# A change to a kernel

A Trainium2 kernel in raw Bass. Each change is traced through the code before it is run; then its result is given, and at the end why.

## The inputs

From the reference program:

~~~python
D_MODEL = 1024
BATCH = 1
SEQ = 256
DEPTH = 1
D_MIX = 2 * D_MODEL
ATTN_WIDTH = D_MIX // 2
SB_HEAD_DIM = 64
SB_HEADS = ATTN_WIDTH // SB_HEAD_DIM
SB_BLOCK = 128
SSD_WIDTH = D_MIX - ATTN_WIDTH
SSD_HEAD_DIM = 64
SSD_HEADS = SSD_WIDTH // SSD_HEAD_DIM
SSD_GROUPS = 2
SSD_STATE = 128
SSD_CONV_K = 4
SSD_CHUNK = 128
SSD_CONV_CH = SSD_WIDTH + 2 * SSD_GROUPS * SSD_STATE
IN_SPLITS = (ATTN_WIDTH, ATTN_WIDTH, ATTN_WIDTH, SSD_WIDTH, SSD_WIDTH,
             SSD_GROUPS * SSD_STATE, SSD_GROUPS * SSD_STATE, SSD_HEADS)
D_IN = sum(IN_SPLITS)
MEM_LEN = 256
XA_HEADS = 4
XA_HEAD_DIM = D_MODEL // XA_HEADS
D_FF = 2816
EPS = 1e-6
D_CONV = 512
CONV_GROUPS = 8
CONV_WIDTH = 3
HG_HEADS = 4
HG_KD = 128
HG_VD = 128
D_HG = HG_HEADS * HG_KD
D_MIX_2 = D_CONV + D_HG
D_IN_2 = 3 * D_CONV + 4 * D_HG
CHUNK = 32
PEER_HEADS = 8
N_KEYS = 128
N_EXPERTS = N_KEYS * N_KEYS
D_QUERY = 256
HALF_Q = D_QUERY // 2
PEER_TOPK = 16
TOKEN_BLOCK = 128
_drawn_inputs = setup_inputs
def setup_inputs(seed=0):
    out = dict(first_inputs(seed))
    for name, value in second_inputs(seed + 1).items():
        if name != "x":
            out[name + "_2"] = value
    return out
def setup_inputs(seed=0):
    import zlib
    import numpy as np
    out = dict(_drawn_inputs(seed))
    spreads = {}
    factors = {'ffn1_post_g': 3.427,
     'conv_b': 2.771,
     'ssd_norm_g': 3.692,
     'attn_norm_g': 3.743,
     'mix_post_g': 2.876,
     'xa_pre_g': 3.299,
     'xa_post_g': 3.294,
     'ffn2_pre_g': 11.729,
     'ffn2_post_g': 20.773,
     'norm_mix_2': 3.147,
     'conv_gain_2': 45.72,
     'hg_lb_logits_2': 8.0,
     'hg_gain_2': 22.562,
     'norm_ffn_2': 31.027,
     'norm_f_2': 7.709}
    for name, (base, spread) in spreads.items():
        noise = np.random.default_rng([zlib.crc32(name.encode()), seed]).standard_normal(out[name].shape)
        drawn = base * np.exp(spread * noise) if base else spread * noise
        out[name] = __import__('jax').numpy.asarray(drawn.astype(out[name].dtype))
    for name, factor in factors.items():
        out[name] = (out[name] * factor).astype(out[name].dtype)
    return out
~~~

## The kernel

This version passes the check below. Parts that the changes do not touch are left out, as marked.

~~~python
from contextlib import ExitStack
import numpy as np
import concourse.bass as bass
from concourse import mybir
F32 = mybir.dt.float32
F32R = mybir.dt.float32r
U32 = mybir.dt.uint32
BF16 = mybir.dt.bfloat16
F16 = mybir.dt.float16
ACT = mybir.ActivationFunctionType
ALU = mybir.AluOpType
AX_X = mybir.AxisListType.X
P = 128
# ... lines 14 to 19 left out
FFN_KT = D_FF // P
# ... lines 21 to 25 left out
STREAM = [
    ("ffn1_up", 44), ("ffn1_down", 22), ("kv0", 4), ("w_in", 44), ("kv1", 4), ("w_out", 16), ("kv2", 4),
    ("xa_q", 8), ("kv3", 4), ("xa_o", 8), ("ffn2_up", 44), ("ffn2_down", 22), ("w_in_2", 28),
# ... lines 29 to 50 left out
HG_CHUNK = 32
# ... lines 52 to 57 left out
        self.engine, self.semaphore, self.count = engine, semaphore, 0
# ... lines 59 to 68 left out
def at(static, dyn=None, scale=1):
    return static if dyn is None else dyn * scale + static
def build(nc, stream, w_dt, cols, small_row, rows, x, mem, keys, out):
# ... lines 72 to 75 left out
    def sem(name):
        return ctx.enter_context(nc.semaphore(name))
    PS = ctx.enter_context(nc.psum_tensor("ps", [P, 4096], F32))
    PAIR = [PS[:, 0:1024], PS[:, 1024:2048]]
    ACC = PS[:, 2048:4096].rearrange("p (t n) -> p t n", t=TT)
# ... lines 81 to 90 left out
    IDENT = sb("ident", [P, P], 64)
    H = sb("h", [P, TT, D], 65)
    XN = sb("xn", [P, TT, D], 73)
# ... lines 94 to 100 left out
    HTH = sb("hT_high", [P, FFN_KT, SEQ], 113, F32R)
    HTL = sb("hT_low", [P, FFN_KT, SEQ], 135, F32R)
# ... lines 103 to 110 left out
    BEFORE = sb("before", [P, P], 95.5)
# ... lines 112 to 182 left out
    GE = sb("expert_w", [P, EXPERT_BLOCKS, SEQ], 79)
    WTH = sb("expert_w_high", [P, 4, SEQ], 48, F32R)
    WTL = sb("expert_w_low", [P, 4, SEQ], 52, F32R)
    LAST_GAIN = sb("last_gain", [P, D], 56)
    RESULT = sb("result", [P, TT, D], 0)
    LAST_EPS = sb("last_eps", [P, 1], 60)
    WDT = sb("w_dt_sb", [P, KT * 16], 201)
    WDTH = sb("w_dt_high", [P, KT * 16], 201.5, F32R)
    WDTL = sb("w_dt_low", [P, KT * 16], 202, F32R)
    SS = sb("ssd_small", [P, 16, 32], 202.5)
    FUTURE = sb("future", [P, P], 204.5)
    FUTURE_R = sb("future_r", [P, P], 205, F32R)
    IDENT_R = sb("ident_r", [P, P], 64.5, F32R)
    CV = sb("conv_out", [P, 12, SEQ], 157)
    XSN = sb("xs_tokens", [P, TT, D], 169)
    AU = sb("adt_upto", [P, 16, P], 113)
    LM = sb("decay", [P, 16, P], 101)
    XD = sb("xs_dt", [P, TT, D], 193)
    XDD = sb("xs_dt_decay", [P, D], 73)
    ST = sb("state", [P, D], 77)
    YS = sb("ssd_out", [P, TT, D], 157)
    BN = sb("b_tokens", [P, 2, P], 121)
    CBM = sb("cb_masked", [P, TT, 2, P], 122)
    YTH = sb("ssd_outT_high", [P, KT, SEQ], 165, F32R)
    YTL = sb("ssd_outT_low", [P, KT, SEQ], 157, F32R)
    ATH = sb("attention_outT_high", [P, KT, SEQ], 113, F32R)
    ATL = sb("attention_outT_low", [P, KT, SEQ], 125, F32R)
    def mixer_dst(n, dyn):
        return R[:, n, :] if dyn is None else R[:, bass.ds(dyn + n, 1), :].rearrange("p a n -> p (a n)")
    def xt_psum(k, tt):
        o = 0 if k == 3 else (0 if k in (1, 5) else 2048) + tt * 1024
        return PS[:, o:o + 1024].rearrange("p (k t) -> p k t", k=KT)
    def hidden_psum(p):
        o = 1024 + (p - 9) * 512 if p >= FFN_PANELS - 2 else 2048 + p % 2 * 512
        return PS[:, o:o + 512]
    def kv_dst(n):
        kv = XAK[:, 4 * n:4 * n + 4, :] if n < 2 else XAV[:, n - 2, :, :]
        return kv.rearrange("p a b -> p (a b)")
    def gate_of(tt):
        return ROUTE[:, tt, 3, :].rearrange("p (h k) -> p h k", h=8)
    def by_head(t, k):
        return t[:, k % 2, :].rearrange("p (h n) -> p h n", h=2)
    loaded = [sem(f"loaded{i}") for i in range(SLOTS)]
    w_high, w_split, w_used = sem("w_high_done"), sem("w_split_done"), sem("w_used")
    const_in, x_in, x1_in, mem_in, row_in = sem("const_in"), sem("x_in"), sem("x1_in"), sem("mem_in"), sem("row_in")
    x_right_in, left_done, right_done, left_square, left_ok, left_gained = (
        sem("x_right_in"), sem("last_left_done"), sem("last_right_done"), sem("last_left_square"), sem("last_left_ok"),
        sem("last_left_gained"))
    out_done = sem("out_done")
    ident_zero, ident_ok = sem("ident_zero"), sem("ident_ok")
    act_chain, dve_chain = sem("act_chain"), sem("dve_chain")
    eps_ok, rms_ok, xn_ok, factor_ok = sem("eps_ok"), sem("rms_ok"), sem("xn_ok"), sem("row_factor_ok")
    xt_ps, xt_high, xt_low = sem("xT_psum"), sem("xT_high_done"), sem("xT_low_done")
    evac_a, evac_d = sem("evac_act"), sem("evac_dve")
    silu_done, hidden_done, ht_ps = sem("silu_done"), sem("hidden_done"), sem("hT_psum")
    ht_high, ht_low = sem("hT_high_done"), sem("hT_low_done")
    prms_ok, acc0_done = sem("post_rms_ok"), sem("result_tile0_done")
    h_done = sem("h_done")
    masks_one, masks_ok, small_in = sem("masks_one"), sem("masks_ok"), sem("small_in")
    sc_ps, sc_sb, abs_done, ln_done, sp_done = (sem("scores_psum"), sem("scores_copied"), sem("abs_done"),
                                                sem("ln_done"), sem("softplus_done"))
    sum_ps, loga_done, a_done, o_ps, o_done = (sem("suffix_psum"), sem("log_a_done"), sem("a_done"),
                                               sem("o_psum"), sem("o_copied"))
    wdt_high, wdt_ok, dt_ps = sem("w_dt_high_done"), sem("w_dt_split"), sem("dt_psum")
    dt_a, dt_d, conv_done, cv_done = sem("dt_act"), sem("dt_dve"), sem("conv_done"), sem("conv_silu")
    xs_ps, xs_sb, cb_ps, cb_ok = sem("xs_psum"), sem("xs_copied"), sem("cb_psum"), sem("cb_masked_done")
    acs_ps, acs_ok, au_ok, row_ps, lm_ok = (sem("a_cumsum_psum"), sem("a_cumsum_ok"), sem("adt_upto_ok"),
                                            sem("a_rows_psum"), sem("decay_exp"))
    m_ok, xd_ok, st_ps, st_ok, y_ps, y_used, y_read = (sem("m_ok"), sem("xs_dt_ok"), sem("state_psum"), sem("state_ok"),
                                               sem("y_psum"), sem("y_used"), sem("y_psum_read"))
    hg_one, hg_ok = sem("hg_masks_one"), sem("hg_masks_ok")
    xs_sc, xs_max, xs_exp, xs_norm = sem("xa_scores"), sem("xa_max"), sem("xa_exp"), sem("xa_norm")
    xp_upper = sem("xa_probsT_upper_ok")
    xp_ps, xp_sb, xo_ps, xo_high, xo_low = (sem("xa_probsT_psum"), sem("xa_probsT_ok"), sem("xa_o_psum"),
                                            sem("xa_o_high"), sem("xa_o_low"))
    c2_d, c2_a, c2_p = sem("conv2_dve"), sem("conv2_act"), sem("conv2_pe")
    hg_d, hg_a, hg_p, u_ok = sem("hg_dve"), sem("hg_act"), sem("hg_pe"), sem("conv_u_ok")
    kv_ps, s_ok = sem("kv_psum"), sem("states_ok")
    keys_in, iota_ok, injected = sem("keys_in"), sem("iota_ok"), sem("residual_in_psum")
    ks_ps, ks_sb, hot_one, hot_ok, hot_used = (
        sem("key_scores_psum"), sem("key_scores_copied"), sem("hot_one"), sem("hot_ok"), sem("hot_used"))
    gd_ok, gexp_ok, route_ok, rt_ps, rt_ok = (sem("gate_diff"), sem("gate_exp"), sem("route_ok"), sem("routeT_psum"),
                                              sem("routeT_ok"))
    gate16_ok, gate_high_ok, low1_ok = sem("gate_16_ok"), sem("gate_high_ok"), sem("gate_low_at_key1_ok")
    one1_ok, key1_ok, key2_ok, g_ps = sem("one_at_key1_ok"), sem("gate_at_key1_ok"), sem("one_at_key2_ok"), sem("gates_psum")
# ... lines 268 to 275 left out
    def _(sp):
# ... lines 277 to 287 left out
        def load(n, dyn=None):
            sp.wait_ge(w_split, at(n - SLOTS + 1, dyn))
            src = stream[n] if dyn is None else stream[bass.ds(dyn + n, 1)].rearrange("a p c -> (a p) c")
# ... lines 291 to 302 left out
    def _(pool):
        pool.memset(IDENT[:], 0.0).then_inc(ident_zero, 1)
        pool.wait_ge(ident_zero, 1)
        pool.affine_select(out=IDENT[:], in_=IDENT[:], compare_op=ALU.not_equal, fill=1.0, base=0,
# ... lines 307 to 317 left out
        pool.dma_start(ROWG[:], rows[0].partition_broadcast(P)).then_inc(row_in, 16)
        def row_gain(k):
            pool.wait_ge(h_done, 2 * k)
            pool.dma_start(ROWG[:], rows[k].partition_broadcast(P)).then_inc(row_in, 16)
# ... lines 322 to 378 left out
        pool.dma_start(LAST_GAIN[:], rows[4].partition_broadcast(P)).then_inc(row_in, 16)
    @block.scalar
    def _(act):
        chain = Chain(act, act_chain)
        def split(n0, count, dyn=None):
            for n in range(n0, n0 + count):
                act.wait_ge(loaded[n % SLOTS], at(16 * (n // SLOTS + 1), dyn, 16 // SLOTS))
                if dyn is not None or n >= SLOTS:
                    act.wait_ge(w_used, at(n - SLOTS + 1, dyn))
                act.activation(WH[:, n % SLOTS, :], RING[:, n % SLOTS, :], ACT.Copy).then_inc(w_high, 1)
        def split_run(n0, count):
            groups = count // SLOTS
            if groups > 1:
                with act.Fori(0, groups) as i:
                    split(n0, SLOTS, i * SLOTS)
            else:
                groups = 0
            split(n0 + groups * SLOTS, count - groups * SLOTS)
        def pre_square(k, src, tt, groups=1, log=False):
            w, n = D // groups, tt * groups
            for g in range(groups):
                chain(act.activation(XN[:, tt, g * w:g * w + w], src[:, tt, g * w:g * w + w], ACT.Square,
                                     accum_out=STAT[:, n + g:n + g + 1]))
            if log:
                chain(act.activation(STAT[:, 4 + n:4 + n + groups], STAT[:, n:n + groups], ACT.Ln, scale=1.0 / w,
                                     bias=STAT[:, EPS_COL:EPS_COL + 1]))
                act.activation(STAT[:, 8 + n:8 + n + groups], STAT[:, 4 + n:4 + n + groups], ACT.Exp,
                               scale=-0.5).then_inc(rms_ok, 1)
                return
            act.activation(STAT[:, 4 + n:4 + n + groups], STAT[:, n:n + groups], ACT.Sqrt, scale=1.0 / w,
                           bias=STAT[:, EPS_COL:EPS_COL + 1]).then_inc(rms_ok, 1)
        def updated_square(k, tt, update):
            act.wait_ge(h_done, update + tt + 1)
            pre_square(k, H, tt)
        def highs(k, gain, tt, high=XTH, kts=range(KT)):
            for kt in kts:
                if kt % 4 == 0:
                    act.wait_ge(xt_ps, 4 * k + 2 * tt + kt // 4 + 1)
                act.activation(high[:, kt, tt * P:(tt + 1) * P], xt_psum(k, tt)[:, kt, :], ACT.Copy,
                               scale=COLS[:, GAIN_COL[gain] + kt:GAIN_COL[gain] + kt + 1]).then_inc(xt_high, 1)
        def evac(stage, dst, n, pair, dyn=None):
            act.wait_ge(w_used, at(BASE[stage] + PB * (n + 1), dyn, PB))
            act.activation(dst(n, dyn)[:, 0:512], pair[:, 0:512], ACT.Copy).then_inc(evac_a, 1)
        def ffn_up(stage, f):
            b, e = BASE[stage], f * FFN_PANELS
            def silu(p, parity, dyn=None):
                act.wait_ge(w_used, at(b + PB * (p + 1), dyn, PB))
                if dyn is not None or e + p >= 2:
                    act.wait_ge(hidden_done, at(e + p - 1, dyn))
                for tt in range(TT):
                    last = act.activation(SG[:, parity, tt, :], PAIR[parity][:, tt * 512:tt * 512 + 256], ACT.Silu,
                                          scale=ROW_FACTOR[:, tt:tt + 1])
                last.then_inc(silu_done, 1)
            def high(p, parity, dyn=None):
                act.wait_ge(ht_ps, at(e + p + 1, dyn))
                act.activation(HTH[:, bass.ds(at(2 * p, dyn, 2), 2), :] if dyn is not None
                               else HTH[:, 2 * p:2 * p + 2, :],
                               hidden_psum(p).rearrange("p (k t) -> p k t", k=2),
                               ACT.Copy).then_inc(ht_high, 1)
            split(b + PB, PB)
            act.wait_ge(factor_ok, 2 * f + 2)
            silu(0, 0)
            with act.Fori(0, (FFN_PANELS - 3) // 2) as i:
                for p in (2, 3):
                    split(b + PB * p, PB, i * (2 * PB))
                    silu(p - 1, (p - 1) % 2, i * 2)
                    high(p - 2, p % 2, i * 2)
            p = FFN_PANELS - 1
            split(b + PB * p, PB)
            silu(p - 1, (p - 1) % 2)
            high(p - 2, p % 2)
            split(b + PB * FFN_PANELS, PB)
            silu(p, p % 2)
            high(p - 1, (p - 1) % 2)
            high(p, p % 2)
        def post_square(k, tt, scratch=XN, acc=ACC, eps=STAT[:, EPS_COL:EPS_COL + 1]):
# ... lines 455 to 458 left out
            chain(act.activation(scratch[:, tt, :], acc[:, tt, :], ACT.Square, accum_out=STAT[:, 16 + tt:17 + tt]))
            act.activation(STAT[:, 18 + tt:19 + tt], STAT[:, 16 + tt:17 + tt], ACT.Sqrt, scale=1.0 / D,
                           bias=eps).then_inc(prms_ok, 1)
        def plain(stage, panels, dst, after=()):
            b = BASE[stage]
            for n in range(panels):
                split(b + PB * (n + 1), PB)
                evac(stage, dst, n, PAIR[n % 2])
# ... lines 467 to 473 left out
        highs(0, "ffn1", 0, kts=range(0, 4))
        split(0, 1)
        highs(0, "ffn1", 0, kts=range(4, 8))
# ... lines 477 to 484 left out
        act.activation(WDTH[:], WDT[:], ACT.Copy).then_inc(wdt_high, 1)
# ... lines 486 to 498 left out
        def after_product(b, post, norm, gain, update, kv, acc):
            post_square(post, 0, acc=acc)
            split(b, 2)
            updated_square(norm, 0, update)
            post_square(post, 1, acc=acc)
# ... lines 504 to 520 left out
        def attention_half(k, fill):
            fill(0)
            if k < 8:
# ... lines 524 to 527 left out
                act.activation(by_head(ZS, k), S_PS[:, :, 0:384], ACT.Copy, scale=0.125).then_inc(sc_sb, 1)
# ... lines 529 to 542 left out
            if k >= 2:
                act.wait_ge(o_ps, k - 1)
                act.activation(AO[:, :, (k - 2) * P:(k - 1) * P].rearrange("p t (h n) -> p h t n", h=2),
                               C_PS[:, :, 384:512].rearrange("p h (t n) -> p h t n", t=TT), ACT.Copy).then_inc(o_done, 1)
            if 1 <= k < 8:
# ... lines 548 to 550 left out
                act.activation(SPH[:], by_head(SPL, k), ACT.Copy).then_inc(sp_high, 1)
        after_product(b + 18, 0, 2, "mix", 0, 0, ACC)
# ... lines 553 to 568 left out
        def tokens_out(tt):
            act.wait_ge(xs_ps, tt + 1)
            act.activation(XSN[:, tt, 0:512], PS[:, 2048:2560], ACT.Copy).then_inc(xs_sb, 1)
# ... lines 572 to 610 left out
        act.activation(ST[:], PS[:, 3072:4096], ACT.Copy).then_inc(st_ok, 1)
# ... lines 612 to 618 left out
        for k in range(10):
# ... lines 620 to 626 left out
            elif k == 7:
# ... lines 628 to 639 left out
        for tt in range(TT):
            act.wait_ge(xs_max, tt + 1)
            for h in range(4):
                n = tt * 4 + h
                last = act.activation(PE_[:, tt, h, :], ACC[:, tt, h * SEQ:(h + 1) * SEQ], ACT.Exp, scale=1.0 / 16,
                                      bias=STAT[:, 32 + n:33 + n], accum_out=STAT[:, 40 + n:41 + n])
            last.then_inc(xs_exp, 1)
        split(BASE["xa_o"], 2)
        act.wait_ge(xp_ps, 1)
        act.activation(PT[:, 0:4, :], XP_PS[0], ACT.Copy).then_inc(xp_sb, 1)
        split(BASE["xa_o"] + 2, 1)
        kv_evac(3)
        split(BASE["xa_o"] + 3, 1)
        for bank in range(4):
            act.wait_ge(xo_ps, bank + 1)
            act.activation(HTH[:, 2 * bank:2 * bank + 2, :],
                           XO_PS[bank].rearrange("p (k t) -> p k t", k=2), ACT.Copy).then_inc(xo_high, 1)
        act.preload_act_table_set("sqrt_and_others")
        b = BASE["xa_o"] + PB
# ... lines 659 to 725 left out
        act.activation(KE[:].rearrange("p t h n -> p (t h n)"), PS[:, 2048:3072], ACT.Copy).then_inc(hg_a, 1)
# ... lines 727 to 730 left out
        act.activation(ST2[:, 0, :, :].rearrange("p h n -> p (h n)"), PS[:, 2048:2560], ACT.Copy).then_inc(s_ok, 1)
# ... lines 732 to 740 left out
        act.activation(HOH[:], HOT_PS, ACT.Copy, scale=COLS[:, HG_GAIN:HG_GAIN + 1]).then_inc(hg_a, 1)
        late_step(26, 2)
        late_panel(6)
        def halves(t, half):
            return t[:, 2 * half:2 * half + 2, :]
        b = BASE["w_out_2"] + PB
        for half in range(2):
            act.wait_ge(c2_d, half + 1)
            act.activation(halves(MS, half), halves(Y, half), ACT.Square).then_inc(c2_a, 1)
        split(b, 1)
        for half in range(2):
            act.wait_ge(c2_p, half + 1)
            m = halves(MS, half).rearrange("p f t -> p (f t)")
# ... lines 754 to 756 left out
        for half in range(2):
            act.wait_ge(c2_d, half + 3)
            act.activation(halves(XTH[:, 4:8, :], half), halves(Y, half), ACT.Copy).then_inc(c2_a, 1)
# ... lines 760 to 771 left out
        def u_tile(n, dyn=None, slot=None):
            act.wait_ge(w_used, at(b + n + 1, dyn))
            if slot is None:
                slot = GE[:, n, :] if dyn is None else GE[:, bass.ds(dyn + n, 1), :].rearrange("p a t -> p (a t)")
            act.activation(slot, PS[:, n % 2 * 512:n % 2 * 512 + SEQ], ACT.Gelu).then_inc(gelu_ok, 1)
            split(b + n + 4, 1, dyn)
        def gate_key1(g, dyn=None):
            act.wait_ge(one1_ok, at(g + 1, dyn))
            if dyn is not None or g >= 2:
                act.wait_ge(g_ps, at(g - 1, dyn))
            for j in range(GROUP):
                gate = GATE_HIGH[:, bass.ds(at(GROUP * g + j, dyn, GROUP), 1)]
                last = act.activation(OAH[:, g % 2, j, :], OAE[:, j // 2, :, j % 2], ACT.Copy, scale=gate)
            last.then_inc(key1_ok, 1)
        for tt in range(TT):
            act.wait_ge(ks_ps, tt + 1)
            act.activation(SC[:, tt, :, :].rearrange("p a n -> p (a n)"), PS[:, 2048:4096], ACT.Copy).then_inc(ks_sb, 1)
# ... lines 789 to 794 left out
        for tt in range(TT):
# ... lines 796 to 800 left out
        for tt in range(TT):
            act.wait_ge(rt_ps, tt + 1)
            t = slice(tt * P, (tt + 1) * P)
            act.activation(KEY_T[:, :, t], PS[:, 1024:1280].rearrange("p (a n) -> p a n", a=2), ACT.Copy)
            act.activation(GATE_HIGH[:, t], PS[:, 1280:1408], ACT.Copy)
            act.activation(GATE_LOW[:, t], PS[:, 1408:1536], ACT.Copy).then_inc(rt_ok, 1)
# ... lines 807 to 815 left out
        def high_half(v, tt):
            t = slice(tt * P, (tt + 1) * P)
            act.activation(WTH[:, v, t], GE[:, v, t], ACT.Copy).then_inc(wt_high, 1)
# ... lines 819 to 824 left out
        def high(v, dyn=None):
            slot = GE[:, v, :] if dyn is None else GE[:, bass.ds(dyn + v, 1), :].rearrange("p a t -> p (a t)")
            act.activation(WTH[:, v % 4, :], slot, ACT.Copy).then_inc(wt_high, 1)
# ... lines 828 to 831 left out
        with act.Fori(0, (EXPERT_BLOCKS - 4) // 4) as i:
            for v in range(4):
                act.wait_ge(w_used, i * 4 + (m + v + 1))
                high(v + 4, i * 4)
# ... lines 836 to 840 left out
        act.activation(MEM[:, 1, 0:512], ACC[:, 1, 0:512], ACT.Square, accum_out=STAT[:, 22:23]).then_inc(left_square, 1)
        act.wait_ge(right_done, 1)
        chain(act.activation(MEM[:, 1, 512:1024], ACC[:, 1, 512:1024], ACT.Square, accum_out=STAT[:, 17:18]))
# ... lines 844 to 846 left out
        act.activation(RESULT[:, 1, 0:512], MEM[:, 1, 0:512], ACT.Copy, scale=STAT[:, 21:22]).then_inc(final_ok, 1)
    @block.vector
    def _(dve):
        chain = Chain(dve, dve_chain)
        def split(n0, count, dyn=None):
            for n in range(n0, n0 + count):
                dve.wait_ge(w_high, at(n + 1, dyn))
                dve.tensor_tensor(WL[:, n % SLOTS, :], RING[:, n % SLOTS, :],
                                  WH[:, n % SLOTS, :].bitcast(F32), ALU.subtract).then_inc(w_split, 1)
        def split_run(n0, count):
            groups = count // SLOTS
            if groups > 1:
                with dve.Fori(0, groups) as i:
                    split(n0, SLOTS, i * SLOTS)
            else:
                groups = 0
            split(n0 + groups * SLOTS, count - groups * SLOTS)
        def inverse(src, dst, width=D):
            chain(dve.tensor_scalar(dst, src, 1.0 / width, EPS, ALU.mult, ALU.add))
            return dve.reciprocal(dst, dst)
        def scaled(k, src, tt, groups=1, log=False):
            w, n = D // groups, tt * groups
            dve.wait_ge(rms_ok, 2 * k + tt + 1)
            if not log:
                chain(dve.reciprocal(STAT[:, 8 + n:8 + n + groups], STAT[:, 4 + n:4 + n + groups]))
            for g in range(groups):
                last = dve.tensor_scalar(XN[:, tt, g * w:g * w + w], src[:, tt, g * w:g * w + w],
                                         STAT[:, 8 + n + g:9 + n + g], None, ALU.mult)
            last.then_inc(xn_ok, 1)
        def row_factor(k, tt):
            dve.wait_ge(rms_ok, 2 * k + tt + 1)
            dve.reciprocal(ROW_FACTOR[:, tt:tt + 1], STAT[:, 4 + tt:5 + tt]).then_inc(factor_ok, 1)
# ... lines 879 to 886 stand in the diff
        def evac(stage, dst, n, pair, dyn=None):
            dve.wait_ge(w_used, at(BASE[stage] + PB * (n + 1), dyn, PB))
            dve.tensor_copy(dst(n, dyn)[:, 512:1024], pair[:, 512:1024]).then_inc(evac_d, 1)
        def ffn_up(stage, f):
            b, e = BASE[stage], f * FFN_PANELS
            def hidden(p, parity, dyn=None):
                dve.wait_ge(silu_done, at(e + p + 1, dyn))
                if dyn is not None or e + p >= 2:
                    dve.wait_ge(ht_ps, at(e + p - 1, dyn))
                for tt in range(TT):
                    last = dve.scalar_tensor_tensor(HN[:, parity, tt, :], PAIR[parity][:, tt * 512 + 256:tt * 512 + 512],
                                                    ROW_FACTOR[:, tt:tt + 1], SG[:, parity, tt, :], ALU.mult, ALU.mult)
                last.then_inc(hidden_done, 1)
            def low(p, parity, dyn=None):
                dve.wait_ge(ht_high, at(e + p + 1, dyn))
                w = bass.ds(at(2 * p, dyn, 2), 2) if dyn is not None else slice(2 * p, 2 * p + 2)
                dve.tensor_tensor(HTL[:, w, :], hidden_psum(p).rearrange("p (k t) -> p k t", k=2),
                                  HTH[:, w, :].bitcast(F32), ALU.subtract).then_inc(ht_low, 1)
            split(b + PB, PB)
            dve.wait_ge(factor_ok, 2 * f + 2)
            hidden(0, 0)
            with dve.Fori(0, (FFN_PANELS - 3) // 2) as i:
                for p in (2, 3):
                    split(b + PB * p, PB, i * (2 * PB))
                    hidden(p - 1, (p - 1) % 2, i * 2)
                    low(p - 2, p % 2, i * 2)
            p = FFN_PANELS - 1
            split(b + PB * p, PB)
            hidden(p - 1, (p - 1) % 2)
            low(p - 2, p % 2)
            split(b + PB * FFN_PANELS, PB)
            hidden(p, p % 2)
            low(p - 1, (p - 1) % 2)
            low(p, p % 2)
# ... lines 921 to 923 left out
        def post_add(k, tt, factor, acc=ACC):
            dve.wait_ge(row_in, 16 * (k + 1))
            post_inverse(k, tt)
            chain(dve.scalar_tensor_tensor(TMP[:, tt, :], acc[:, tt, :], STAT[:, 20 + tt:21 + tt],
# ... lines 928 to 933 left out
        def plain(stage, panels, dst, after=()):
            b = BASE[stage]
            for n in range(panels):
                split(b + PB * (n + 1), PB)
                evac(stage, dst, n, PAIR[n % 2])
# ... lines 939 to 944 left out
        lows(0, "ffn1", 0, kts=range(0, 4))
        split(0, 1)
        lows(0, "ffn1", 0, kts=range(4, 8))
# ... lines 948 to 966 left out
        def after_product(b, post, factor, norm, gain, update, kv, acc):
            post_add(post, 0, factor, acc)
# ... lines 969 to 971 left out
            post_add(post, 1, factor, acc)
# ... lines 973 to 1020 left out
        after_product(b + 18, 0, 0.5, 2, "mix", 0, 0, ACC)
# ... lines 1022 to 1100 left out
        dve.tensor_copy(IDENT_R[:], IDENT[:]).then_inc(future_r, 1)
# ... lines 1102 to 1141 left out
        for k in range(10):
# ... lines 1143 to 1147 left out
            elif k == 2:
# ... lines 1149 to 1153 left out
            elif k == 7:
# ... lines 1155 to 1165 left out
        for tt in range(TT):
            dve.wait_ge(xs_sc, tt + 1)
            s = slice(tt * 4, tt * 4 + 4)
            chain(dve.reduce_max(STAT[:, 24:32][:, s], ACC[:, tt, :].rearrange("p (h m) -> p h m", h=4), AX_X))
            dve.tensor_scalar(STAT[:, 32:40][:, s], STAT[:, 24:32][:, s], -1.0 / 16, None, ALU.mult).then_inc(xs_max, 1)
        for tt in range(TT):
# ... lines 1172 to 1176 left out
        split(BASE["xa_o"], 2)
        dve.wait_ge(xp_ps, 2)
        dve.tensor_copy(PT[:, 4:8, :], XP_PS[1]).then_inc(xp_upper, 1)
        split(BASE["xa_o"] + 2, 1)
        kv_evac(3)
        split(BASE["xa_o"] + 3, 1)
        for bank in range(4):
            dve.wait_ge(xo_high, bank + 1)
            k2 = slice(2 * bank, 2 * bank + 2)
            dve.tensor_tensor(HTL[:, k2, :], XO_PS[bank].rearrange("p (k t) -> p k t", k=2),
                              HTH[:, k2, :].bitcast(F32), ALU.subtract).then_inc(xo_low, 1)
        b = BASE["xa_o"] + PB
# ... lines 1189 to 1280 left out
        for tt in range(TT):
# ... lines 1282 to 1309 left out
        def halves(t, half):
# ... lines 1311 to 1314 left out
        for half in range(2):
            dve.tensor_tensor(halves(Y, half), halves(Y, half), halves(BG, half), ALU.mult).then_inc(c2_d, 1)
# ... lines 1317 to 1323 left out
        for half in range(2):
            dve.wait_ge(c2_a, half + 5)
            dve.tensor_tensor(halves(XTL[:, 4:8, :], half), halves(Y, half), halves(XTH[:, 4:8, :], half).bitcast(F32),
                              ALU.subtract).then_inc(c2_d, 1)
        split(b + 1, 3)
        def add_product(tt):
            dve.tensor_tensor(H[:, tt, :], H[:, tt, :], ACC[:, tt, :], ALU.add).then_inc(h_done, 1)
# ... lines 1331 to 1350 left out
        def best16(values, rows, top, places):
            def each(instruction):
                for r in range(rows):
                    last = instruction(r)
                    if r < rows - 1:
# ... lines 1356 to 1369 left out
        for tt in range(TT):
# ... lines 1371 to 1406 left out
        for tt in range(TT):
            dve.tensor_tensor(gate_of(tt), gate_of(tt),
                              GSUM[:, tt, :].unsqueeze(2).to_broadcast([P, 8, 16]), ALU.mult).then_inc(gate16_ok, 1)
        for tt in range(TT):
            dve.wait_ge(gate16_ok, tt + 1)
            dve.tensor_copy(GATE16[:, tt, :], ROUTE[:, tt, 3, :]).then_inc(gate16_ok, 1)
        for tt in range(TT):
            dve.wait_ge(gate16_ok, tt + 3)
            dve.tensor_copy(ROUTE[:, tt, 2, :], GATE16[:, tt, :]).then_inc(gate_high_ok, 1)
        for tt in range(TT):
# ... lines 1417 to 1422 left out
        def hot1(g, dyn=None):
            if dyn is not None or g >= 1:
# ... lines 1425 to 1428 left out
        def hot2(g, dyn=None):
            if dyn is not None or g >= 2:
# ... lines 1431 to 1435 left out
        def low1(g, dyn=None):
            dve.wait_ge(one1_ok, at(g + 1, dyn))
            if dyn is not None or g >= 2:
# ... lines 1439 to 1448 left out
        def block_weighed(s, dyn=None, late=True):
# ... lines 1450 to 1453 left out
            slot = GE[:, n, :] if dyn is None else GE[:, bass.ds(dyn + n, 1), :].rearrange("p a t -> p (a t)")
# ... lines 1455 to 1499 left out
        def low(v, dyn=None):
            dve.wait_ge(wt_high, at(v + 5, dyn))
            slot = GE[:, v, :] if dyn is None else GE[:, bass.ds(dyn + v, 1), :].rearrange("p a t -> p (a t)")
# ... lines 1503 to 1505 left out
        with dve.Fori(0, (EXPERT_BLOCKS - 4) // 4) as i:
            for v in range(4):
                low(v + 4, i * 4)
                split(m + v + 4, 1, i * 4)
        dve.wait_ge(row_in, 16 * 5)
        post_inverse(4, 0)
        dve.scalar_tensor_tensor(RESULT[:, 0, :], ACC[:, 0, :], STAT[:, 20:21], LAST_GAIN[:], ALU.mult, ALU.mult
                                 ).then_inc(final_ok, 1)
        dve.wait_ge(left_square, 1)
        dve.tensor_scalar(STAT[:, 23:24], STAT[:, 22:23], 1.0 / D, EPS, ALU.mult, ALU.add).then_inc(left_ok, 1)
        dve.tensor_tensor(MEM[:, 1, 0:512], ACC[:, 1, 0:512], LAST_GAIN[:, 0:512], ALU.mult).then_inc(left_gained, 1)
        dve.wait_ge(prms_ok, 10)
        dve.reciprocal(STAT[:, 21:22], STAT[:, 19:20]).then_inc(left_gained, 1)
        dve.wait_ge(left_gained, 2)
        dve.scalar_tensor_tensor(RESULT[:, 1, 512:1024], ACC[:, 1, 512:1024], STAT[:, 21:22], LAST_GAIN[:, 512:1024],
                                 ALU.mult, ALU.mult).then_inc(right_final, 1)
    @block.tensor
    def _(pe):
        def product(out, high, low, w_hi, w_lo, start, stop):
            pe.matmul(out, high, w_hi, start=start, stop=False, skip_group_check=True)
            pe.matmul(out, low, w_hi, start=False, stop=False, skip_group_check=True)
            return pe.matmul(out, high, w_lo, start=False, stop=stop, skip_group_check=True)
        def turn_tile(k, tt):
            if k == 0:
                pe.wait_ge(ident_ok, 1)
                pe.wait_ge(x1_in if tt else x_in, 16)
            elif k == 6:
                pe.wait_ge(h_done, 5 + tt)
            else:
                pe.wait_ge(xn_ok, XN_OK[k] + tt + 1)
            rows = H if k in (0, 6) else XN
            for kt in range(KT):
                if k == 0 and tt == 0 and kt == 4:
                    pe.wait_ge(x_right_in, 16)
                last = pe.transpose(xt_psum(k, tt)[:, kt, :], rows[:, tt, kt * P:(kt + 1) * P], IDENT[:])
                if kt % 4 == 3:
                    last.then_inc(xt_ps, 1)
        def turned(k, tt, kts):
            if k is not None:
                pe.wait_ge(xt_low, 16 * k + 8 * tt + kts)
        def panel_tokens(n0, pair, dyn=None, blocks=range(PB), high=XTH, low=XTL):
            for b in blocks:
                s = (n0 + b) % SLOTS
                pe.wait_ge(w_split, at(n0 + b + 1, dyn))
                for kt in (2 * b, 2 * b + 1):
                    w = slice((kt % 2) * 512, (kt % 2) * 512 + 512)
                    for tt in range(TT):
                        t = slice(tt * P, (tt + 1) * P)
                        last = product(pair[:, tt * 512:(tt + 1) * 512], high[:, kt, t], low[:, kt, t],
                                       WH[:, s, w], WL[:, s, w], kt == 0, kt == KT - 1)
                last.then_inc(w_used, 1)
        def panel_features(n0, pair, dyn=None, blocks=range(PB), high=XTH, low=XTL, norm=None):
            for b in blocks:
                s = (n0 + b) % SLOTS
                pe.wait_ge(w_split, at(n0 + b + 1, dyn))
                turned(norm, 1, 2 * b + 2)
                for kt in (2 * b, 2 * b + 1):
                    for ft in range(4):
                        w = slice((kt % 2) * 512 + ft * P, (kt % 2) * 512 + (ft + 1) * P)
                        last = product(pair[:, ft * SEQ:(ft + 1) * SEQ], WH[:, s, w], WL[:, s, w],
                                       high[:, kt, :], low[:, kt, :], kt == 0 and ft % 2 == 0, kt == KT - 1)
                last.then_inc(w_used, 1)
        def plain(stage, kinds, norm):
            for n, kind in enumerate(kinds):
                if n >= 2:
                    pe.wait_ge(evac_a, EVAC[stage] + n - 1)
                    pe.wait_ge(evac_d, EVAC[stage] + n - 1)
                if n:
                    (panel_tokens if kind == "t" else panel_features)(BASE[stage] + PB * n, PAIR[n % 2])
                else:
                    panel_features(BASE[stage], PAIR[0], norm=norm)
        def panel_by_tile(b, norm, turn_after):
            for tt in range(TT):
                t = slice(tt * P, (tt + 1) * P)
                for n in range(PB):
# ... lines 1581 to 1590 left out
                    elif n == turn_after:
                        turn_tile(norm, 1)
        def ffn_up(stage, f, norm, turn_after):
            b, e = BASE[stage], f * FFN_PANELS
            def up(p, parity, dyn=None):
                if dyn is not None or e + p >= 2:
                    pe.wait_ge(hidden_done, at(e + p - 1, dyn))
                panel_tokens(b + PB * p, PAIR[parity], None if dyn is None else dyn * PB)
            def turn(p, parity, dyn=None):
                pe.wait_ge(hidden_done, at(e + p + 1, dyn))
                if dyn is not None or e + p >= 2:
                    pe.wait_ge(ht_low, at(e + p - 1, dyn))
                for ft in range(2):
                    for tt in range(TT):
                        o = ft * SEQ + tt * P
                        last = pe.transpose(hidden_psum(p)[:, o:o + P], HN[:, parity, tt, ft * P:(ft + 1) * P], IDENT[:])
                last.then_inc(ht_ps, 1)
            if e:
                pe.wait_ge(hidden_done, e - 1)
            panel_by_tile(b, norm, turn_after)
            up(1, 1)
            turn(0, 0)
            with pe.Fori(0, (FFN_PANELS - 3) // 2) as i:
                for p in (2, 3):
                    up(p, p % 2, i * 2)
                    turn(p - 1, (p - 1) % 2, i * 2)
            p = FFN_PANELS - 1
            up(p, p % 2)
            turn(p - 1, (p - 1) % 2)
            pe.wait_ge(ht_low, e + FFN_PANELS - 2)
            down = stage.replace("up", "down")
            rows_product(down, FFN_KT, range(2))
            turn(p, p % 2)
            rows_product(down, FFN_KT, range(2, 6))
            pe.wait_ge(ht_low, e + FFN_PANELS)
        def row_block(stage, kt, tt, high, low, acc, kts):
            n, t = BASE[stage] + kt, slice(tt * P, (tt + 1) * P)
            for half in range(2):
                w = slice(half * 512, half * 512 + 512)
                last = product(acc[:, tt, w], high[:, kt % high.shape[1], t], low[:, kt % high.shape[1], t],
                               WH[:, n % SLOTS, w], WL[:, n % SLOTS, w], kt == 0, kt == kts - 1)
            return last
        def rows_product(stage, kts, part, high=HTH, low=HTL, acc=ACC, norm=None):
            for kt in part:
                pe.wait_ge(w_split, BASE[stage] + kt + 1)
# ... lines 1636 to 1642 stand in the diff
                    pe.wait_ge(halves, 5 + (kt - kts + TAIL) // 2)
# ... lines 1644 to 1649 stand in the diff
            (panel_features if n < 2 else panel_tokens)(BASE[f"kv{n}"], KV_PAIR[n], None, blocks, MTH, MTL)
        def kv_out(n):
            pe.wait_ge(evac_a, EVAC[f"kv{n}"] + 1)
            pe.wait_ge(evac_d, EVAC[f"kv{n}"] + 1)
        turn_tile(0, 0)
        ffn_up("ffn1_up", 0, 0, 0)
        rows_product("ffn1_down", FFN_KT, range(6, 9))
        turn_tile(1, 0)
        rows_product("ffn1_down", FFN_KT, range(9, 11))
        turn_tile(1, 1)
        rows_product("ffn1_down", FFN_KT, range(11, FFN_KT - TAIL))
        rows_tail("ffn1_down", FFN_KT)
        turned(1, 1, KT)
        kv_panel(0, range(0, 2))
        turn_tile(2, 0)
        kv_panel(0, range(2, 3))
        turn_tile(2, 1)
        kv_panel(0, range(3, 4))
        def scores(k):
            if k:
                pe.wait_ge(sc_sb, k)
            for h in range(2):
                d = slice(64 * h, 64 * h + 64)
                q, key = QT[k // 4][d, k % 4, :], KTT[k // 4][d, k % 4, :]
                pe.matmul(S_PS[:, h, 0:SEQ], key[:, 0:P], q, start=True, stop=True)
                last = pe.matmul(S_PS[:, h, SEQ:384], key[:, P:SEQ], q[:, P:SEQ], start=True, stop=True)
            last.then_inc(sc_ps, 1)
        def suffix_sums(k):
            if k:
# ... lines 1679 to 1729 left out
        def xs_tokens(tt):
            for ft in range(8):
                last = pe.transpose(PS[:, 2048 + ft * P:2048 + (ft + 1) * P], CV[:, ft, tt * P:(tt + 1) * P], IDENT[:])
# ... lines 1733 to 1748 left out
        for tt in range(TT):
# ... lines 1750 to 1763 left out
        for g in range(2):
            pe.transpose(PS[:, 3200 + g * P:3328 + g * P], CV[:, 8 + g, 0:P], IDENT[:])
        for tt in range(TT):
# ... lines 1767 to 1801 left out
        for k in range(10):
# ... lines 1803 to 1814 left out
            if k == 3:
                turned(3, 0, KT)
                turn_tile(3, 1)
            elif k == 4:
                turned(3, 1, KT)
            if k < 6:
                mix(8 + k // 2, range(k % 2 * 2, k % 2 * 2 + 2))
                if k == 2:
                    projected(8)
                    turn_tile(3, 0)
            elif k < 8:
# ... lines 1826 to 1830 left out
        turn_tile(4, 0)
        rows_product("w_out", 16, range(4, 5), YTH, YTL, ACC_LO)
        turn_tile(4, 1)
# ... lines 1834 to 1836 left out
        rows_tail("w_out", 16, ATH, ATL, ACC_LO)
        kv_panel(2, range(0, 2))
        turn_tile(5, 0)
        kv_panel(2, range(2, 3))
        turn_tile(5, 1)
# ... lines 1842 to 1845 left out
        pe.wait_ge(evac_a, EVAC["xa_q"] + 2)
        pe.wait_ge(evac_d, EVAC["xa_q"] + 2)
        for tt in range(TT):
            for h in range(4):
                for ft in (2 * h, 2 * h + 1):
                    last = pe.matmul(ACC[:, tt, h * SEQ:(h + 1) * SEQ], XQ[:, ft, tt * P:(tt + 1) * P], XAK[:, ft, :],
                                     start=ft % 2 == 0, stop=ft % 2 == 1)
            last.then_inc(xs_sc, 1)
        kv_panel(3, range(1, 3))
        for half in range(2):
            for h in (2 * half, 2 * half + 1):
                for tt in range(TT):
                    pe.wait_ge(xs_norm, tt + 1)
                    for mt in range(2):
                        last = pe.transpose(XP_PS[half][:, 2 * h + mt - 4 * half, tt * P:(tt + 1) * P],
                                            PE_[:, tt, h, mt * P:(mt + 1) * P], IDENT[:])
            last.then_inc(xp_ps, 1)
        kv_panel(3, range(3, 4))
        pe.wait_ge(xp_sb, 1)
        for ft in range(8):
            if ft == 4:
                pe.wait_ge(xp_upper, 1)
                kv_out(3)
            for mt in range(2):
                last = pe.matmul(XO_PS[ft // 2][:, ft % 2 * SEQ:(ft % 2 + 1) * SEQ],
                                 XAV[:, ft // 4, mt, ft % 4 * P:ft % 4 * P + P], PT[:, ft // 2 * 2 + mt, :],
                                 start=mt == 0, stop=mt == 1)
            if ft % 2:
                last.then_inc(xo_ps, 1)
        for kt in range(4):
# ... lines 1876 to 1883 stand in the diff
        turn_tile(7, 0)
        def late(n, blocks=range(PB)):
            if n >= 2 and 0 in blocks:
                pe.wait_ge(evac_a, EVAC["w_in_2"] + n - 1)
                pe.wait_ge(evac_d, EVAC["w_in_2"] + n - 1)
            if n:
                (panel_tokens if n == 3 else panel_features)(BASE["w_in_2"] + PB * n, PAIR[n % 2], None, blocks)
            else:
                panel_by_tile(BASE["w_in_2"], 7, 1)
        def keys_to_tokens():
            pe.wait_ge(hg_d, 5)
            for tt in range(TT):
                for h in range(4):
                    o = 2048 + (tt * 4 + h) * P
                    last = pe.transpose(PS[:, o:o + P], KEN[:, h, tt * P:(tt + 1) * P], IDENT[:])
            last.then_inc(hg_p, 1)
        def chunk_scores():
            pe.wait_ge(hg_d, 7)
            for tt in range(TT):
                for h in range(4):
                    o, t = 3072 + (tt * 4 + h) * P, slice(tt * P, (tt + 1) * P)
                    last = pe.matmul(PS[:, o:o + P], KD[:, h, t], QD[:, h, t], start=True, stop=True)
            last.then_inc(hg_p, 1)
        def chunk_kv(tt):
            for j in range(4 - tt):
                rows = slice(HG_CHUNK * j, HG_CHUNK * (j + 1))
                for h in range(4):
                    last = pe.matmul(PS[:, 2048 + j * 512 + h * P:2048 + j * 512 + (h + 1) * P], KE[rows, tt, h, :],
                                     V2[rows, tt, h * P:(h + 1) * P], start=True, stop=True,
                                     tile_position=(HG_CHUNK * j, 0))
            last.then_inc(kv_ps, 1)
        def head_products(tt):
# ... lines 1916 to 1920 left out
            for n in range(max(1, 4 * tt), 4 * tt + 4):
                rows = slice(HG_CHUNK * (n % 4), HG_CHUNK * (n % 4 + 1))
                for h in range(4):
                    o = base + h * P
                    last = pe.matmul(PS[rows, o:o + P], QD[:, h, n * HG_CHUNK:(n + 1) * HG_CHUNK],
                                     ST2[:, n - 1, h, :], start=False, stop=True, skip_group_check=True)
            last.then_inc(hg_p, 1)
        def turn_heads(tt):
            pe.wait_ge(hg_d, 9 + tt)
            for h in range(4):
                last = pe.transpose(HOT_PS[:, h, tt * P:(tt + 1) * P], HO[:, tt, h, :], IDENT[:])
# ... lines 1932 to 1966 left out
        rows_tail("w_out_2", 8, XTH, XTL, halves=c2_d)
        turn_tile(8, 0)
        turn_tile(8, 1)
# ... lines 1970 to 1973 left out
        def u_block(n, dyn=None):
            s, bank = n % SLOTS, n % 2
            if dyn is not None or n >= 2:
# ... lines 1977 to 1987 left out
        for tt in range(TT):
# ... lines 1989 to 1996 left out
        for tt in range(TT):
            for half in range(2):
                w = slice(half * 512, half * 512 + 512)
                last = pe.matmul(ACC[:, tt, w], IDENT[:], H[:, tt, w], start=True, stop=False, skip_group_check=True)
# ... lines 2001 to 2007 left out
        for tt in range(TT):
# ... lines 2009 to 2012 left out
            for a in range(4):
                last = pe.transpose(PS[:, 1024 + a * P:1152 + a * P], ROUTE[:, tt, a, :], IDENT[:])
            last.then_inc(rt_ps, 1)
        def gates(g, dyn=None):
# ... lines 2017 to 2019 left out
            if dyn is not None or g >= 2:
# ... lines 2021 to 2037 left out
        def v_half(v, tt, end=False):
            t = slice(tt * P, (tt + 1) * P)
            for half in range(2):
                w = slice(half * 512, half * 512 + 512)
                last = product(ACC[:, tt, w], WTH[:, v % 4, t], WTL[:, v % 4, t], WH[:, v % SLOTS, w], WL[:, v % SLOTS, w],
# ... lines 2043 to 2066 left out
        for half, done in enumerate((left_done, right_done)):
            w = slice(half * 512, half * 512 + 512)
            for v in range(EXPERT_BLOCKS - TAIL, EXPERT_BLOCKS):
                last = product(ACC[:, 1, w], WTH[:, v % 4, P:SEQ], WTL[:, v % 4, P:SEQ], WH[:, v % SLOTS, w],
# ... lines 2071 to 2082 left out
def kernel(**inputs):
# ... lines 2084 to 2106 left out
    arrays = {
# ... lines 2108 to 2111 left out
        "rows": np.stack([g["ffn1_post_g"], g["mix_post_g"], g["xa_post_g"], g["ffn2_post_g"], g["norm_f_2"]]),
# ... lines 2113 to 2122 left out
~~~

## The check

Each version is built for the chip and then run in the instruction-level simulator with its race detector on. The run must end, and the outputs must be finite and agree with the reference within bounds. A version can fail by a data race, a semaphore race, a deadlock, NaN or inf, wrong values, a read of memory that it has not written, or a refusal by the build. The simulator fills memory that was never written with NaN and refuses most reads of bytes that still belong to an earlier tile.

## Change 1, to the kernel above

~~~diff
--- before.py
+++ after.py
@@ -879,8 +879,7 @@
         def lows(k, gain, tt, high=XTH, low=XTL, kts=range(KT)):
             t = slice(tt * P, (tt + 1) * P)
             for kt in kts:
-                if kt % 4 == 0:
-                    dve.wait_ge(xt_high, 16 * k + 8 * tt + kt + 4)
+                dve.wait_ge(xt_high, 16 * k + 8 * tt + kt + 1)
                 dve.scalar_tensor_tensor(low[:, kt, t], xt_psum(k, tt)[:, kt, :],
                                          COLS[:, GAIN_COL[gain] + kt:GAIN_COL[gain] + kt + 1],
                                          high[:, kt, t].bitcast(F32), ALU.mult, ALU.subtract).then_inc(xt_low, 1)
@@ -1636,7 +1635,7 @@
                 turned(norm, 1, kt % KT + 1)
                 row_block(stage, kt, 0, high, low, acc, kts)
                 row_block(stage, kt, 1, high, low, acc, kts).then_inc(w_used, 1)
-        def rows_tail(stage, kts, high=HTH, low=HTL, acc=ACC, halves=None):
+        def rows_tail(stage, kts, high=HTH, low=HTL, acc=ACC, halves=None, turn=None):
             for kt in range(kts - TAIL, kts):
                 pe.wait_ge(w_split, BASE[stage] + kt + 1)
                 if halves:
@@ -1644,6 +1643,8 @@
                 last = row_block(stage, kt, 0, high, low, acc, kts)
             last.then_inc(acc0_done, 1)
             for kt in range(kts - TAIL, kts):
+                if turn is not None and kt == kts - 1:
+                    turn_tile(turn, 0)
                 row_block(stage, kt, 1, high, low, acc, kts).then_inc(w_used, 1)
         pe.wait_ge(ident_ok, 1)
         def kv_panel(n, blocks=range(PB)):
@@ -1876,8 +1877,7 @@
             pe.wait_ge(xo_low, kt // 2 + 1)
             rows_product("xa_o", 8, range(kt, kt + 1))
         pe.wait_ge(xo_low, 4)
-        rows_tail("xa_o", 8)
-        turn_tile(6, 0)
+        rows_tail("xa_o", 8, turn=6)
         ffn_up("ffn2_up", 1, 6, 2)
         rows_product("ffn2_down", FFN_KT, range(6, FFN_KT - TAIL))
         rows_tail("ffn2_down", FFN_KT)
~~~

### Trace

1. The hunks.
- Hunk 1, DVE `lows`: the wait on `xt_high` once per four `kt` (`+ kt + 4`) becomes a wait per `kt` (`+ kt + 1`). It touches `xt_psum(k, tt)`, XTH/XTL, `xt_high` and `xt_low`.
- Hunk 2: `rows_tail` gains `turn=None`.
- Hunk 3: `turn_tile(turn, 0)` is inserted before the last tile-1 `row_block`. It touches `h_done`, `xt_ps`, `w_used` and PSUM.
- Hunk 4: `rows_tail("xa_o", 8, turn=6)` replaces `rows_tail("xa_o", 8)` followed by `turn_tile(6, 0)`.

2. Bank layout of `xt_psum`. It is `PS[:, o:o + 1024]` rearranged with `k=KT`. The calls `kts=range(0, 4)` and `range(4, 8)` and the factor `8 * tt` give KT = 8, so each `kt` has 128 fp32 columns (512 bytes). For k=0, tt=0, o = 2048. Then kt 0..3 lie in columns 2048..2559 (bank 4) and kt 4..7 in 2560..3071 (bank 5), on all 128 partitions. Four consecutive `kt` share one bank, which is the grouping of the old wait.

3. Producer of `xt_high`. ACT `highs` issues `act.activation(high[:, kt, ...], xt_psum(k, tt)[:, kt, :], ACT.Copy, ...).then_inc(xt_high, 1)`, one increment per `kt`. Its only wait is `xt_ps` at `kt % 4 == 0`. For k=0, tt=0: wait `xt_ps >= 1`, then four back-to-back reads of bank 4, which take `xt_high` to 1, 2, 3, 4.

4. Does the new wait still cover the SBUF read of `high[:, kt, t]`?
- k=0, tt=0, kt=0 waits for 1, the copy of kt 0.
- kt=3 waits for 4.
- k=0, tt=1, kt=7 waits for 0+8+7+1 = 16, the sixteenth copy.
- k=6, tt=0, kt=0 waits for 97, against the old 100.

Each value is reached by the activation that wrote that slice, and ACT is the only printed incrementer. PE's transpose is ordered through ACT's `xt_ps` wait. The SBUF side is closed by `+ kt + 1`.

5. Do ACT and DVE still stay off the same bank? The old code made DVE wait for `xt_high >= 4` before kt 0, so all four ACT reads of bank 4 had completed. ACT then moved to bank 5 while DVE worked in bank 4.

The new code, on the first call `lows(0, "ffn1", 0, kts=range(0, 4))`:
- DVE kt=0 waits for `xt_high >= 1`, then reads columns 2048..2175.
- ACT kt=1 reads 2176..2303, kt=2 reads 2304..2431, kt=3 reads 2432..2559. No wait on `xt_low` or any DVE semaphore stands between them in `highs`.
- DVE kt=1 is released at 2 while ACT kt=2 and kt=3 remain, and DVE kt=2 at 3 while ACT kt=3 remains.
- Only DVE kt=3 (wait 4) is behind all of ACT's reads of bank 4.

The same holds in bank 5: DVE kt=4 waits for 5, while ACT kt 5..7 are unordered with it.

The Trainium skill, page "PSUM — Partial Sum Buffer", states that any two engines on one bank and quadrant collide. That includes a ScalarE read against a VectorE read on disjoint columns, and the page says to guard by bank rather than by address. The kernel is raw Bass, so nothing adds the missing edge. ACT kt=1 starts as kt=0 ends, which is the moment DVE kt=0 is released, so overlap is the natural schedule. This is an unordered PSUM bank conflict in the first norm of the kernel, repeated at every `lows` call.

6. Hunks 3 and 4, destination of the moved transposes. `xt_psum(6, 0)` has o = 2048 + 0, columns 2048..3071, which is `ACC[:, 0, :]` (banks 4 and 5). The remaining `row_block(stage, 7, 1, ...)` writes `ACC[:, 1, w]`, columns 3072..4095 (banks 6 and 7).
- The banks are disjoint, so the transposes clear no written-bits of tile 1's open group.
- `pe.wait_ge(h_done, 5 + tt)` travels with `turn_tile` and is unchanged at 5, so the overwrite of tile 0 keeps the guard it had against the post-norm readers.
- ACT and DVE readers of banks 4 and 5 now overlap a PE write in banks 6 and 7, which are other banks.

7. Can the earlier `h_done >= 5` wait form a cycle? It now precedes the last `w_used` increment of `xa_o`. The fifth `h_done` comes from `post_add` of tile 0, behind `post_square` of tile 0. `acc0_done` is incremented before the tile-1 loop, so it has been issued by then. A cycle needs a `split` or another wait on that last `w_used` ahead of tile 0's update on ACT or DVE. The lines that decide this (455 to 458, 659 to 725, 1189 to 1280) are left out. It stays open.

8. Other callers of `rows_tail` pass no `turn`, so their streams are unchanged. The count of `xt_ps` increments is the same, two per `turn_tile`, in the same order among turns.

9. Weighing. The bank conflict of step 5 follows from printed lines. It arises at k=0, long before the `xa_o` stage, and nothing orders it on any schedule. The possible deadlock of step 7 is unproven and comes much later. The run is expected to stop on the ACT read against DVE read of bank 4, as a data race.

Verdict before the run: it fails with a data race (chance of passing: 12 in 100).

### Result

The version failed with a data race.

~~~text
PsumBankConflict: PSUM bank conflict (core 0): DVE READ(ps) and the earlier Activation READ(ps) both use PSUM bank 4, partitions 0-31, and nothing orders them: the earlier instruction is Activation instruction #4 and engine DVE is only synchronized with Activation instructions through #1.
Prior Instruction I-309 : ACT Activation out=[dt.float32r@xT_high_52_set+768:[[2048, 128], [1, 128]]] in=[dt.float32@ps_set+2432:[[4096, 128], [1, 128]], 0, dt.float32@cols_59_set+11:[[157, 128], [1, 1]], 0] func=ActivationFunctionType.Copy  update:S[xT_high_done]++1
Current Instruction I-2216 : DVE TensorScalarPtr wait:S[xT_high_done]>=1 out=[dt.float32r@xT_low_53_set:[[2048, 128], [1, 128]]] in=[dt.float32@ps_set+2048:[[4096, 128], [1, 128]], dt.float32@cols_59_set+8:[[157, 128], [1, 1]], dt.float32@xT_high_52_set:[[2048, 128], [1, 128]]] op0=AluOpType.mult reverse0=False op1=AluOpType.subtract reverse1=False apply_transpose=False is_tensor_scalar_addr=False is_scalar_tensor_tensor=True is_tensor_tensor_scan=False negate_second_output=False  update:S[xT_low_done]++1
~~~

## Trying a fix

Step 5 found this fault. DVE I-2216 is `lows` at kt 0, reading `ps_set+2048` after `xT_high_done>=1`; ACT I-309 is `highs` at kt 3, reading `ps_set+2432`. Both use bank 4, and the wait covers Activation #1, not #4. Each DVE read needs all four copies of its bank done.

~~~diff
--- before.py
+++ after.py
@@ -880,5 +880,6 @@
             t = slice(tt * P, (tt + 1) * P)
             for kt in kts:
-                dve.wait_ge(xt_high, 16 * k + 8 * tt + kt + 1)
+                if kt % 4 == 0:
+                    dve.wait_ge(xt_high, 16 * k + 8 * tt + kt + 4)
                 dve.scalar_tensor_tensor(low[:, kt, t], xt_psum(k, tt)[:, kt, :],
                                          COLS[:, GAIN_COL[gain] + kt:GAIN_COL[gain] + kt + 1],
~~~

At kt 0 and kt 4 DVE again waits for the fourth copy of the bank, so no ACT copy of that bank is left unordered with `lows`. The moved `turn_tile(6, 0)` stays. It writes banks 4 and 5 while the last row block writes 6 and 7, and it needs only the tile 0 update. A cycle through left-out splits or a second hidden conflict remains possible, but is unlikely. Chance of passing: 88 in 100.

The patched version passed the check.

The run confirms that the four-copy wait closes the conflict and that the moved `turn_tile(6, 0)` passes the check; the patched version was not run on a chip. This cures the fault and adds no more order than the bank needs. It takes back hunk 1 whole, and with it the overlap of `lows` with later `highs` copies of the same bank. Hunks 2 to 4 stay. The forecast's claims that the moved `turn_tile(6, 0)` needs only the tile 0 update, and that a cycle is unlikely, rested partly on left-out lines.

## Why change 1 failed

The rule comes from the Trainium skill, "PSUM — Partial Sum Buffer": two engines must not use one bank and quadrant at once, reads against reads on disjoint columns included. Before the change, `+ kt + 4` at `kt % 4 == 0` put all four ACT reads of a bank ahead of DVE's. By that page a chip is harmed too, with `PSUM_COLLISION` and wrong read data where the accesses overlap (not run).

The trace in hindsight. Step 5 decided it, and the run bears it out. Step 7 rested on left-out lines and left a possible cycle through `h_done` and `w_used` open. The failing run stopped at k=0 and could not settle it. The patched version keeps `rows_tail("xa_o", 8, turn=6)` and ran to its end, so there is no such cycle in it. Step 6's guard through `h_done` also rested on left-out lines of `post_add`. The patched version writes the same columns at the earlier point in PE's stream, and the check found no conflict there.

To carry over. When a wait in front of a PSUM read is made finer in raw Bass, map each slice to its 512-column fp32 bank and check that every access of the other engine to that bank and quadrant, reads included, is still ordered before or after the read, by the new value or by another wait. A wait over four 128-column slices may be guarding the bank as well as the SBUF operand.
